# A change to a kernel

A Trainium2 kernel in Tile. Each change is traced through the code before it is run; then its result is given, and at the end why.

## The inputs

From the reference program:

~~~python
D_MODEL = 2048
BATCH = 1
SEQ = 256
DEPTH = 1
N_META = 16
BLOCK_Q = 128
D_MIX = D_MODEL
D_ATTN = D_MIX // 2
D_CONV = D_MIX - D_ATTN
ATTN_HEAD_DIM = 128
N_ATTN_HEADS = D_ATTN // ATTN_HEAD_DIM
CONV_GROUP_DIM = 128
N_CONV_GROUPS = D_CONV // CONV_GROUP_DIM
GROUP_DIM = 128
N_GROUPS = D_MIX // GROUP_DIM
CONV_WIDTH = 3
D_FF = -(-8 * D_MODEL // (3 * 256)) * 256
D_IN = 3 * D_ATTN + 3 * D_CONV + N_ATTN_HEADS
EPS = 1e-6
NEG = -1e30
GRID_W = 64
CTX_LEN = 256
MLA_HEADS = 8
MLA_NOPE = 128
MLA_ROPE = 64
MLA_V = 128
MLA_Q_RANK = 512
MLA_KV_RANK = 512
MLA_SCALE = (MLA_NOPE + MLA_ROPE) ** -0.5
ROPE_BASE = 10000.0
NA_HEADS = 4
NA_HEAD_DIM = 128
NA_KH = 8
NA_KW = 16
NA_SCALE = NA_HEAD_DIM ** -0.5
FN_GROUPS = 4
FN_CH = 128
MLA_WIDTH = MLA_HEADS * MLA_V
NA_WIDTH = NA_HEADS * NA_HEAD_DIM
FN_WIDTH = FN_GROUPS * FN_CH
MIX_WIDTH = MLA_WIDTH + NA_WIDTH + FN_WIDTH
IN_SPLITS = (MLA_Q_RANK, MLA_KV_RANK, MLA_ROPE, NA_WIDTH, NA_WIDTH, NA_WIDTH, FN_WIDTH)
def setup_inputs(seed=0):
    out = dict(first_inputs(seed))
    for name, value in second_inputs(seed + 1).items():
        if name != "x":
            out[name + "_2"] = value
    return out
def setup_inputs(seed=0):
    import zlib
    import numpy as np
    out = dict(_drawn_inputs(seed))
    spreads = {}
    factors = {'out_gain': 3.505,
     'norm_ffn': 4.808,
     'final_norm': 2.731,
     'g_attn_2': 8.0,
     'g_ffn_2': 4.315,
     'g_q_2': 8.0,
     'g_kv_2': 8.0,
     'na_rpb_2': 8.0,
     'conv_b_2': 4.97,
     'g_final_2': 2.781}
    for name, (base, spread) in spreads.items():
        noise = np.random.default_rng([zlib.crc32(name.encode()), seed]).standard_normal(out[name].shape)
        drawn = base * np.exp(spread * noise) if base else spread * noise
        out[name] = __import__('jax').numpy.asarray(drawn.astype(out[name].dtype))
    for name, factor in factors.items():
        out[name] = (out[name] * factor).astype(out[name].dtype)
    return out
~~~

## The kernel

This version passes the check below. Parts that the changes do not touch are left out, as marked.

~~~python
from contextlib import ExitStack
import numpy as np
import concourse.bacc as bacc
import concourse.bass as bass
import concourse.tile as tile
from concourse import mybir
from concourse.bass_utils import run_bass_kernel_spmd
F32 = mybir.dt.float32
F32R = mybir.dt.float32r
AF = mybir.ActivationFunctionType
ALU = mybir.AluOpType
AX = mybir.AxisListType
P = 128
D = 2048
KT = 16
S = 256
NM = 16
TX = S + NM
FF = 44
EPS = 1e-6
NEG = -1e30
NAS = 128 ** -0.5
MLAS = 192 ** -0.5
THIRDS = [(0, 16), (16, 30), (30, 44)]
MOD_PER_NS = 0.27e-3
LN_EXP = "natural_log_exp_and_others"
U = 8
BUFS = {
    "m0": 1, "m1": 1, "m2": 1, "m3": 1, "m4": 1, "m5": 1, "n4": 3, "s2a": 2, "s2b": 2, "s1a": 2, "s1b": 2,
    "s1c": 5, "gr": 2, "gv": 1, "gt": 1, "kr": 1, "nm": 2, "ll": 2, "mx": 2, "ca": 1, "cb": 1, "cc": 1,
}
PHASES = {"w1": 130, "w2": 264, "w3": 122, "w4": 264}
COLS = {}
def _cols():
    o = 0
    for name, n in (
        ("norm_mix", 16), ("out_gain", 16), ("norm_ffn", 16), ("final_norm", 16), ("g_attn", 16),
        ("g_ffn", 16), ("g_final", 16), ("g_q", 4), ("g_kv", 4), ("conv_w", 24), ("conv_w_2", 264),
        ("conv_b_2", 88), ("b_mod", 96), ("b_f", 1),
    ):
        COLS[name] = o
        o += n
    return o
NCOLS = _cols()
class Meter:
    def __init__(self, engine, cost):
        self.engine, self.cost, self.t = engine, cost, 0.0
    def __getattr__(self, name):
        f = getattr(self.engine, name)
        def call(*args, **kw):
            self.t += self.cost(name, args, kw)
            return f(*args, **kw)
        return call
def _free(ap):
    n = 1
    for x in ap.shape[1:]:
        n *= x
    return n
def _dve_cost(name, args, kw):
    out = args[0] if args else kw["out"]
    if name == "memset":
        return 0.0
    n = _free(args[1]) if name == "tensor_reduce" else _free(out)
    return 65 + n / (1.92 if name == "tensor_scalar" else 0.96)
def _pe_cost(name, args, kw):
    rhs = kw.get("rhs", args[1] if len(args) > 1 else None)
    n = _free(rhs)
    if name == "transpose":
        return 110.0
    if rhs.dtype == F32R:
        return 213.0 if n < 256 else 2 + n / 2.4
    return 8 + 4 * n / 2.4
class Stream:
    RAW = 4
    BUFS = 4
    LOOK = 3
    def __init__(self, nc, vector, ctx, tc, drams, hook):
# ... lines 78 to 80 left out
        self.raw_pool = ctx.enter_context(tc.tile_pool(name="wraw", bufs=self.RAW))
        self.w_pool = ctx.enter_context(tc.tile_pool(name="wsplit", bufs=self.BUFS))
# ... lines 83 to 87 left out
        self.raw = {}
        self.units = {}
    def load(self, n):
        while self.loaded < min(n, len(self.drams)):
            name, c = self.drams[self.loaded]
            t = self.raw_pool.tile([P, U, P], F32, tag="raw", name="raw")
            self.nc.sync.dma_start(out=t, in_=self.dr[name][c])
            self.raw[self.loaded] = t
            self.loaded += 1
    def prep(self, u):
        while self.prepped <= min(u, len(self.drams) - 1):
            v = self.prepped
            self.load(v + 1)
            src = self.raw.pop(v)
            wh = self.w_pool.tile([P, U, P], F32R, tag="wh", name="wh")
            wl = self.w_pool.tile([P, U, P], F32R, tag="wl", name="wl")
            self.nc.scalar.copy(wh, src)
            self.vector.tensor_tensor(wl, src, wh.bitcast(F32), op=ALU.subtract)
            self.units[v] = (wh, wl)
            self.units.pop(v - self.BUFS, None)
            self.load(v + 1 + self.RAW)
            self.prepped += 1
            self.hook()
    def take(self, key, look=None):
        u, i = divmod(self.pos, U)
        self.order[self.drams[u][0]].append(key)
        self.prep(u + (self.LOOK if look is None else look))
        self.pos += 1
        wh, wl = self.units[u]
        return wh, wl, i
    def pad(self):
        while self.pos % U:
            self.order[self.drams[self.pos // U][0]].append(None)
            self.pos += 1
def body(tc, d, ctx):
    nc = tc.nc
    V, A, T, G = Meter(nc.vector, _dve_cost), nc.scalar, Meter(nc.tensor, _pe_cost), nc.gpsimd
    const = ctx.enter_context(tc.tile_pool(name="const", bufs=1))
    big = ctx.enter_context(tc.tile_pool(name="big", bufs=1))
    scr = ctx.enter_context(tc.tile_pool(name="scr", bufs=1))
    pp = ctx.enter_context(tc.tile_pool(name="pp", bufs=3, space=bass.MemoryType.PSUM))
    ps2 = ctx.enter_context(tc.tile_pool(name="ps2", bufs=2, space=bass.MemoryType.PSUM))
    ps1 = ctx.enter_context(tc.tile_pool(name="ps1", bufs=1, space=bass.MemoryType.PSUM))
    tasks = []
    def tick():
        for g in list(tasks):
            try:
                next(g)
            except StopIteration:
                tasks.remove(g)
    def go(g):
        if next(g, tasks) is not tasks:
            tasks.append(g)
    def drain_until(act, k):
        while k not in act.done:
            tick()
    def drain():
        while tasks:
            tick()
    def pj():
        return pp.tile([P, 512], F32, tag="pj", name="pj")
    def st(shape, tag, dt=F32):
        return scr.tile(shape, dt, tag=tag, name=tag, bufs=BUFS[tag])
    MODW = 1024
# ... lines 152 to 156 left out
    modx = const.tile([P, 2, 96], F32, name="modx")
    modc = const.tile([P, 2, 32], F32, name="modc")
# ... lines 159 to 173 left out
    def mod_load():
        i = mod["i"]
        while mod["ld"] < min(i + 3, len(mod_list)) and mod_list[mod["ld"]][:2] == mod_list[i][:2]:
            mod_load_one()
# ... lines 178 to 203 left out
    def mod_one():
        next(mod["gen"], None)
    def hook():
        tick()
        V.t = max(V.t, T.t - 3000)
        if mod["on"] and mod["i"] < len(mod_list):
            while V.t + 1000 < T.t and mod["i"] < len(mod_list) and mod["n"] < (T.t - mod["t0"]) * MOD_PER_NS:
                t = V.t
                mod_one()
                if V.t == t:
                    break
                mod["n"] += 1
    ws = Stream(nc, V, ctx, tc, d, hook)
    cols = const.tile([P, NCOLS], F32, name="cols")
    A.preload_act_table_set(LN_EXP)
    nc.sync.dma_start(out=cols, in_=d["cols"])
    resid = const.tile([P, KT, TX], F32, name="resid")
    xr = resid[:, :, NM:TX]
    for g in range(4):
        nc.sync.dma_start(out=resid[:, 4 * g:4 * g + 4, :], in_=d["xT"][:, 4 * g:4 * g + 4, :])
        ws.load(g + 1)
    ident = const.tile([P, P], F32, name="ident")
    nc.sync.dma_start(out=ident, in_=d["ident"])
    ones = const.tile([P, P], F32, name="ones")
    V.memset(ones, 1.0)
    def col(name, i, n=1):
        o = COLS[name] + i
        return cols[:, o:o + n]
    class Act:
        def __init__(self, parts):
            self.parts = parts
            self.t = []
            self.done = set()
            for tl, n in parts:
                self.t += [(tl, i) for i in range(n)]
        def h(self, k, a=None, b=None):
            tl, i = self.t[k]
            return tl[:, i, 0, a:b]
        def l(self, k, a=None, b=None):
            tl, i = self.t[k]
            return tl[:, i, 1, a:b]
    def slots_a(n):
        return Act([
            (big.tile([P, 8, 2, n], F32R, tag="A1", name="A1"), 8),
            (big.tile([P, 4, 2, n], F32R, tag="A2a", name="A2a"), 4),
            (big.tile([P, 4, 2, n], F32R, tag="A2b", name="A2b"), 4),
        ])
    def slots_b(n):
        return Act([
            (big.tile([P, 8, 2, n], F32R, tag="B1", name="B1"), 8),
            (big.tile([P, 8, 2, n], F32R, tag="B2", name="B2"), 8),
        ])
    def split_from(act, k, src):
        h = act.h(k)
        A.copy(h, src)
        V.tensor_tensor(act.l(k), src, h.bitcast(F32), op=ALU.subtract)
        act.done.add(k)
    def mm3(out, tk, act, k, a, b, start, stop):
        wh, wl, i = tk
        assert k in act.done
        T.matmul(out, lhsT=wh[:, i, :], rhs=act.h(k, a, b), start=start, stop=False)
        T.matmul(out, lhsT=wh[:, i, :], rhs=act.l(k, a, b), start=False, stop=False)
        T.matmul(out, lhsT=wl[:, i, :], rhs=act.h(k, a, b), start=False, stop=stop)
    def proj(keys, act, ks, a, b, mid=None):
        pss = [pj() if i < 3 else ps2.tile([P, 512], F32, tag="S", name="S") for i in range(len(keys))]
        for n, k in enumerate(ks):
            for (w, c), ps in zip(keys, pss):
                mm3(ps[:, :b - a], ws.take((w, k, c)), act, k, a, b, n == 0, n == len(ks) - 1)
            if mid is not None:
                mid(n)
        return pss
    def proj_nat(w, act, nk, toks, c0, look=None, taken=None):
        pss = [pj() for _ in toks]
        for k in range(nk):
            if taken is None:
                tk = [ws.take((w, k, c0 + c)) for c in range(4)]
            else:
                tk = taken[k]
            wh, wl, i = tk[0]
            assert i % 4 == 0
            for t, ps in zip(toks, pss):
                xh, xl = act.h(k, P * t, P * t + P), act.l(k, P * t, P * t + P)
                T.matmul(ps, lhsT=xh, rhs=wh[:, i:i + 4, :], start=k == 0, stop=False)
                T.matmul(ps, lhsT=xh, rhs=wl[:, i:i + 4, :], start=False, stop=False)
                T.matmul(ps, lhsT=xl, rhs=wh[:, i:i + 4, :], start=False, stop=k == nk - 1)
        return pss
    def po(shape=(P, 512)):
        return ps1.tile(list(shape), F32, tag="po", name="po")
    def rsqrt(v, out):
        t = st([P, v.shape[-1]], "gt")
        A.activation(out, v, AF.Ln)
        A.activation(out, out, AF.Exp, scale=-0.5)
        A.activation(t, out, AF.Square)
        V.scalar_tensor_tensor(out=t, in0=t, scalar=-0.5, in1=v, op0=ALU.mult, op1=ALU.mult)
        V.scalar_tensor_tensor(out=out, in0=t, scalar=1.5, in1=out, op0=ALU.add, op1=ALU.mult)
    def rstd_of(ps, n, out):
        v = st([P, out.shape[-1]], "gv")
        V.tensor_scalar(v, ps, 1.0 / n, EPS, op0=ALU.mult, op1=ALU.add)
        rsqrt(v, out)
    h1 = slots_b(TX)
    acc = const.tile([P, 512], F32, name="acc")
    accs = st([P, TX], "s2b")
    def x_prep(k):
        g = col("norm_mix", k)
        h = h1.h(k)
        A.activation(h, resid[:, k, :], AF.Copy, scale=g)
        V.scalar_tensor_tensor(
            out=h1.l(k), in0=resid[:, k, :], scalar=g, in1=h.bitcast(F32), op0=ALU.mult, op1=ALU.subtract
        )
        h1.done.add(k)
        x = resid[:, k, :]
        if k == 0:
            G.tensor_tensor(acc[:, :TX], x, x, op=ALU.mult)
        elif k < 10:
            sq = st([P, TX], "s1c")
            G.tensor_tensor(sq, x, x, op=ALU.mult)
            G.tensor_tensor(acc[:, :TX], acc[:, :TX], sq, op=ALU.add)
        elif k == 10:
            A.activation(accs, x, AF.Square)
        else:
            sq = st([P, TX], "s1b")
            A.activation(sq, x, AF.Square)
            V.tensor_tensor(accs, accs, sq, op=ALU.add)
    rstds = st([P, 2, TX], "kr")
    rstd, rstd_sq = rstds[:, 0, :], rstds[:, 1, :]
    def x_stat():
        ps = po()
        T.matmul(ps[:, :TX], lhsT=ones, rhs=accs, start=True, stop=False)
        T.matmul(ps[:, :TX], lhsT=ones, rhs=acc[:, :TX], start=False, stop=True)
        rstd_of(ps[:, :TX], D, rstd)
        A.activation(rstd_sq, rstd, AF.Square)
    for k in range(KT):
        x_prep(k)
        if k in (0, 2, 5):
            ws.prep(ws.prepped)
    masks = st([P, 144 + TX], "cc")
    nc.sync.dma_start(out=masks, in_=d["masks"])
    mask0, mask1 = masks[:, 0:144], masks[:, 144:]
    sel = st([8, 8 * P], "ca")
    nc.sync.dma_start(out=sel, in_=d["sel"])
    csums = st([8, 2, 256 + TX], "cb")
    csum = [csums[:, 0, :], csums[:, 1, :]]
    V.memset(csums[:, :, 0:256], 0.0)
    y1 = slots_a(S)
    ALLK = list(range(KT))
    cs_box = {}
    def f_evac(ps):
        ft = st([8, 3, TX], "n4")
        fw = st([8, 2, TX], "n4")
        z, t, s = (ft[:, i, :] for i in range(3))
        w, q = fw[:, 0, :], fw[:, 1, :]
        V.tensor_tensor(z, ps[0:8, :TX], rstd[0:8, :], op=ALU.mult)
        V.tensor_scalar(z, z, col("b_f", 0)[0:8], None, op0=ALU.add)
        yield
        A.activation(t, z, AF.Abs)
        A.activation(t, t, AF.Tanh, scale=0.5)
        A.preload_act_table_set(LN_EXP)
        yield
        V.tensor_scalar(s, t, 3.0, None, op0=ALU.add)
        V.reciprocal(s, s)
        V.tensor_scalar(t, t, -1.0, 1.0, op0=ALU.mult, op1=ALU.add)
        V.tensor_tensor(s, s, t, op=ALU.mult)
        V.tensor_tensor(w, s, s, op=ALU.mult)
# ... lines 367 to 370 left out
        V.scalar_tensor_tensor(out=q, in0=q, scalar=1.0, in1=s, op0=ALU.add, op1=ALU.mult)
        V.tensor_scalar(z, z, 0.0, None, op0=ALU.min)
# ... lines 373 to 384 left out
    def gnorm(z, sq, j):
        yield
        yield
        yield
        ps = po()
        T.matmul(ps[:, :S], lhsT=ones, rhs=sq, start=True, stop=True)
        r = st([P, S], "gr")
        rstd_of(ps[:, :S], P, r)
        yield
        V.scalar_tensor_tensor(out=z, in0=z, scalar=col("out_gain", j), in1=r, op0=ALU.mult, op1=ALU.mult)
        split_from(y1, j, z)
    def attn1(h, q, hd):
        while "t" not in cs_box:
            yield
        for _ in range(4 if h == 0 else 2):
# ... lines 400 to 403 left out
        for i, n in ((0, 144), (1, TX)):
            ps = ps2.tile([P, 512], F32, tag="S", name="S")
# ... lines 406 to 408 left out
        tv = po()
        T.transpose(tv[:, 0:128], vt[:, 16:144], ident)
        T.transpose(tv[:, 128:256], vt[:, 144:272], ident)
        T.transpose(tv[0:16, 256:384], vt[:, 0:16], ident)
        vn = st([P, 384], "s2a")
        prob = []
        nm = st([P, 2], "nm")
        l = st([P, 2], "ll")
        for i, n in ((0, 144), (1, TX)):
            p = hd[:, 3 * TX:3 * TX + n] if i == 0 else hd[:, 2 * TX:3 * TX]
            V.tensor_tensor_reduce(
                p, sc[i][:, :n], mask0 if i == 0 else mask1, -1.0, -NEG * 10, ALU.add, ALU.min, nm[:, i:i + 1]
            )
            prob.append(p)
        A.copy(vn[:, 0:256], tv[:, 0:256])
        A.copy(vn[0:16, 256:384], tv[0:16, 256:384])
        for i, n in ((0, 144), (1, TX)):
            A.activation(
                prob[i], prob[i], AF.Exp, bias=nm[:, i:i + 1], scale=-1.0, accum_out=l[:, i:i + 1]
            )
        V.reciprocal(l, l)
# ... lines 430 to 433 left out
        t0 = ps2.tile([P, 512], F32, tag="T", name="T0")
        t1 = ps2.tile([P, 512], F32, tag="T", name="T1")
        T.transpose(t0[:, 0:128], prob[0][:, 16:144], ident)
        T.transpose(t0[:, 128:256], prob[1][:, 16:144], ident)
        T.transpose(t0[:, 256:384], prob[1][:, 144:272], ident)
        T.transpose(t1[0:16, 0:128], prob[0][:, 0:16], ident)
        T.transpose(t1[0:16, 128:256], prob[1][:, 0:16], ident)
        ptm = st([P, 512 + 128], "s2b")
        pt, pm = ptm[:, 0:384], ptm[0:16, 384:640]
        A.copy(pt, t0[:, :384])
        V.tensor_copy(pm, t1[0:16, :256])
        yield
        ps = po()
        T.matmul(ps[:, :S], lhsT=vn[:, 0:128], rhs=pt[:, 0:256], start=True, stop=False)
        T.matmul(ps[:, :S], lhsT=vn[0:16, 256:384], rhs=pm, start=False, stop=False)
        T.matmul(ps[:, 128:256], lhsT=vn[:, 128:256], rhs=pt[:, 256:384], start=False, stop=True)
        o = st([P, S], "s1b")
        sq = st([P, S], "s1c")
        A.copy(o, ps[:, :S])
        A.activation(sq, ps[:, :S], AF.Square)
        yield from gnorm(o, sq, h)
    def q_evac(ps):
        q = st([P, S], "s1a")
        V.scalar_tensor_tensor(out=q, in0=ps[:, :S], scalar=NAS, in1=rstd[:, NM:], op0=ALU.mult, op1=ALU.mult)
        return q
    def kv_evac(ps, t):
        V.tensor_tensor(t, ps[:, :TX], rstd, op=ALU.mult)
    def head_tile():
        return st([P, 4 * TX], "n4")
    def first_group():
        pss = [pj() for _ in range(3)]
        keys = [("w_in_f", 0), ("w_in", 0), ("w_in", 8)]
        rng = [(0, TX), (NM, TX), (0, TX)]
        for k in ALLK:
            for (w, c), (a, b), ps in zip(keys, rng, pss):
                mm3(ps[:, :b - a], ws.take((w, k, c)), h1, k, a, b, k == 0, k == KT - 1)
            if k == 13:
                x_stat()
        return pss
    pf, pq, pk = first_group()
    q = q_evac(pq)
    hd = head_tile()
    kv_evac(pk, hd[:, 0:TX])
    go(f_evac(pf))
    mod["on"] = True
    mod["t0"] = T.t
    for h in range(8):
        if h > 0:
            q = q_evac(proj([("w_in", h)], h1, ALLK, NM, TX)[0])
            hd = head_tile()
            kv_evac(proj([("w_in", 8 + h)], h1, ALLK, 0, TX)[0], hd[:, 0:TX])
        kv_evac(proj([("w_in", 16 + h)], h1, ALLK, 0, TX)[0], hd[:, TX:2 * TX])
        go(attn1(h, q, hd))
    def conv_mix(ps, gc, u, y, box, j):
        V.tensor_tensor(u, ps[:, :258], gc, op=ALU.mult)
        V.tensor_tensor(u, u, rstd_sq[:, 14:TX], op=ALU.mult)
        yield
        A.activation(y, u[:, 2:258], AF.Copy, scale=col("conv_w", 16 + j))
        yield
        V.scalar_tensor_tensor(out=y, in0=u[:, 1:257], scalar=col("conv_w", 8 + j), in1=y, op0=ALU.mult, op1=ALU.add)
        V.scalar_tensor_tensor(out=y, in0=u[:, 0:256], scalar=col("conv_w", j), in1=y, op0=ALU.mult, op1=ALU.add)
        V.tensor_tensor(y, y, rstd[:, NM:], op=ALU.mult)
        box.append(y)
    def conv_out(ps, box, j):
        while not box:
            yield
        y = box[0]
        z = st([P, S], "s1b")
        sq = st([P, S], "s1c")
        V.tensor_tensor(z, ps[:, :S], y, op=ALU.mult)
        yield
        A.activation(sq, z, AF.Square)
        yield from gnorm(z, sq, 8 + j)
    for j in range(8):
        ps = proj([("w_in", 32 + j)], h1, ALLK, 14, TX)[0]
        cv = st([P, 3, TX], "n4")
        gc, u, y = cv[:, 0, :258], cv[:, 1, :258], cv[:, 2, :S]
        A.copy(gc, ps[:, :258])
        box = []
        go(conv_mix(proj([("w_in", 40 + j)], h1, ALLK, 14, TX)[0], gc, u, y, box, j))
        go(conv_out(proj([("w_in", 24 + j)], h1, ALLK, NM, TX)[0], box, j))
    ws.pad()
    hf = slots_b(S)
    def acc_add(sq, first):
        if first:
            V.tensor_copy(acc[:, :S], sq)
        else:
            V.tensor_tensor(acc[:, :S], acc[:, :S], sq, op=ALU.add)
    def out1_evac(ps, j):
# ... lines 523 to 525 left out
        h = hf.h(j)
        sq = st([P, S], "s1c")
        A.activation(h, xr[:, j, :], AF.Copy, scale=g)
        A.activation(sq, xr[:, j, :], AF.Square)
        yield
        V.scalar_tensor_tensor(
            out=hf.l(j), in0=xr[:, j, :], scalar=g, in1=h.bitcast(F32), op0=ALU.mult, op1=ALU.subtract
        )
        hf.done.add(j)
        acc_add(sq, j == 0)
    def groups_first(n, first):
        yield list(range(first))
        for j in range(first, n):
            yield [j]
    mod["on"] = False
    for js in groups_first(KT, 5):
        mod["on"] = len(js) == 1
        mid = (lambda n: drain() if n == 14 else None) if len(js) > 1 else None
        pss = proj([("w_out", j) for j in js], y1, ALLK, 0, S, mid)
        for j, ps in zip(js, pss):
            go(out1_evac(ps, j))
    ws.pad()
    rf = st([P, S], "kr")
    def ffn1_stat():
        ps = po()
        T.matmul(ps[:, :S], lhsT=ones, rhs=acc[:, :S], start=True, stop=True)
        rstd_of(ps[:, :S], D, rf)
    def g_evac(ps, g):
        t = g["t"] = st([P, S], "s1b")
        V.tensor_tensor(t, ps[:, :S], rf, op=ALU.mult)
        yield
        A.activation(t, t, AF.Silu)
        yield
        V.tensor_tensor(t, t, rf, op=ALU.mult)
        g["done"] = True
    def u_evac(ps, g, act, i):
        while "done" not in g:
            yield
        g = g["t"]
        V.tensor_tensor(g, ps[:, :S], g, op=ALU.mult)
        yield
        h = act.h(i)
        A.copy(h, g)
        yield
        V.tensor_tensor(act.l(i), g, h.bitcast(F32), op=ALU.subtract)
        act.done.add(i)
    mod["ln"] = False
    act = slots_a(S)
    acc2 = acc
    def down1_evac(ps, j, last):
        V.tensor_tensor(xr[:, j, :], xr[:, j, :], ps[:, :S], op=ALU.add)
        if last:
            yield
            sq = st([P, 512], "s2a")
            A.activation(sq[:, 0:S], xr[:, j, :], AF.Square)
            A.activation(sq[:, S:], xr[:, j, :], AF.Square, scale=col("final_norm", j))
            yield
            if j == 0:
                V.tensor_copy(acc2, sq)
            else:
                V.tensor_tensor(acc2, acc2, sq, op=ALU.add)
    ctx_state = {}
    def mod_finish_a():
        for t, n in ((modx, 96), (modc, 32)):
            V.tensor_tensor(t[:, 0, 0:32], t[:, 0, 0:32], t[:, 1, 0:32], op=ALU.add)
            V.tensor_tensor(t[:, 0, 0:32], t[:, 0, 0:32], col("b_mod", 0, 32), op=ALU.add)
            V.scalar_tensor_tensor(
                out=t[:, 1, 0:16], in0=t[:, 0, 16:32], scalar=1.0, in1=col("g_attn", 0, 16),
                op0=ALU.add, op1=ALU.mult,
            )
    def mod_finish_b():
        V.tensor_tensor(modx[:, 0, 32:96], modx[:, 0, 32:96], modx[:, 1, 32:96], op=ALU.add)
        V.tensor_tensor(modx[:, 0, 32:96], modx[:, 0, 32:96], col("b_mod", 32, 64), op=ALU.add)
        V.scalar_tensor_tensor(
            out=modx[:, 1, 64:80], in0=modx[:, 0, 64:80], scalar=1.0, in1=col("g_ffn", 0, 16),
            op0=ALU.add, op1=ALU.mult,
        )
    def norm_group(src, r, gt, go_, sht, sho, dst, g):
        t = st([P, 4, S], "n4")
        rb = r.unsqueeze(1).to_broadcast([P, 4, S])
        V.tensor_tensor(t, src, rb, op=ALU.mult)
        yield
        for i in range(4):
            k = 4 * g + i
            A.activation(
                t[:, i, :], t[:, i, :], AF.Identity,
                scale=gt[:, go_ + k:go_ + k + 1], bias=sht[:, sho + k:sho + k + 1],
            )
            A.copy(dst.h(k), t[:, i, :])
# ... lines 615 to 619 left out
    def ctx_prep():
        mod_finish_a()
        ca = st([P, 4, S], "n4")
        for g in range(4):
            t = st([P, 4, S], "n4") if g else ca
            G.dma_start(out=t, in_=d["ctxT"][:, 4 * g:4 * g + 4, :])
            A.activation(t, t, AF.Square)
            if g:
                V.tensor_tensor(ca, ca, t, op=ALU.add)
            yield
        V.tensor_tensor(ca[:, 0:2, :], ca[:, 0:2, :], ca[:, 2:4, :], op=ALU.add)
        V.tensor_tensor(ca[:, 0, :], ca[:, 0, :], ca[:, 1, :], op=ALU.add)
        yield
        ps = po()
        T.matmul(ps[:, :S], lhsT=ones, rhs=ca[:, 0, :], start=True, stop=True)
        rc = st([P, S], "gr")
        rstd_of(ps[:, :S], D, rc)
        yield
        ch = slots_b(S)
        ctx_state["h"] = ch
        for g in range(4):
            t = st([P, 4, S], "n4")
            G.dma_start(out=t, in_=d["ctxT"][:, 4 * g:4 * g + 4, :])
            yield
            yield from norm_group(t, rc, modc[:, 1, :], 0, modc[:, 0, :], 0, ch, g)
    first = True
    for ti, (f0, f1) in enumerate(THIRDS):
        act.done.clear()
        lst = [(w, f) for f in range(f0, f1) for w in ("w_gate", "w_up")]
        g = None
        i = 0
        while i < len(lst):
            n = 5 if first else 1
            mid = (lambda n: ffn1_stat() if n == 8 else None) if first else None
            first = False
            keys = lst[i:i + n]
            pss = proj(keys, hf, ALLK, 0, S, mid)
            for (w, f), ps in zip(keys, pss):
                if w == "w_gate":
                    g = {}
                    go(g_evac(ps, g))
                else:
                    go(u_evac(ps, g, act, f - f0))
                if n > 1:
                    drain()
            i += n
        last = ti == 2
        if last:
            while mod["i"] < len(mod_list):
                mod_one()
            A.preload_act_table_set(LN_EXP)
            go(ctx_prep())
        for j in range(KT):
            ps = pj()
            for k in range(f0, f1):
                if k == f1 - 1 and j == 0:
                    drain_until(act, k - f0)
                mm3(ps[:, :S], ws.take(("w_down", k, j)), act, k - f0, 0, S, k == f0, k == f1 - 1)
            go(down1_evac(ps, j, last))
    ws.pad()
    mod_finish_b()
    xh = slots_a(S)
    def x2_norm():
        for _ in range(4):
            yield
        ps = po()
        T.matmul(ps, lhsT=ones, rhs=acc2, start=True, stop=True)
        r1 = st([P, S], "gr")
        r2 = st([P, S], "gr")
        v2 = st([P, S], "s1a")
        V.tensor_copy(v2, ps[:, S:])
        rstd_of(ps[:, :S], D, r1)
        yield
        t = st([P, S], "s1a")
        V.tensor_tensor(t, r1, r1, op=ALU.mult)
        V.tensor_tensor(t, t, v2, op=ALU.mult)
        rstd_of(t, D, r2)
        yield
        for g in range(4):
            for i in range(4):
                k = 4 * g + i
                V.scalar_tensor_tensor(
                    out=xr[:, k, :], in0=xr[:, k, :], scalar=col("final_norm", k), in1=r1,
                    op0=ALU.mult, op1=ALU.mult,
                )
            yield
            yield from norm_group(xr[:, 4 * g:4 * g + 4, :], r2, modx[:, 1, :], 0, modx[:, 0, :], 0, xh, g)
            yield
    kns = [st([P, 2, 512], "m%d" % i) for i in range(2)]
    vns = [st([P, 2, 512], "m%d" % i) for i in (2, 3)]
    kr = st([P, 512], "kr")
    ckvc = st([P, 4, S], "m4")
    def kn(h):
        return kns[h // 2][:, h % 2, :]
    def vn(t):
        return vns[t // 2][:, t % 2, :]
    ch = ctx_state["h"]
    dftl = st([P, 2, 2, S], "ca")
    G.dma_start(out=dftl, in_=d["dftl"])
    cb = st([P, 4, S], "cb")
    rope, wfn = cb[:, 0:2, :], cb[:, 2:4, :].rearrange("p a (b c) -> p (a b) c", c=P)
    G.dma_start(out=rope, in_=d["rope"])
    G.dma_start(out=wfn, in_=d["w_fnet"])
    cc = st([P, 3 * P], "cc")
    perm, dftc = cc[:, 0:P], cc[:, P:]
    G.dma_start(out=perm, in_=d["perm"])
    G.dma_start(out=dftc, in_=d["dftc"])
    tasks.append(x2_norm())
    def lat_norm(src, gain):
        sq = st([P, 4, S], "n4")
        A.activation(sq, src, AF.Square)
        yield
        V.tensor_tensor(sq[:, 0:2, :], sq[:, 0:2, :], sq[:, 2:4, :], op=ALU.add)
# ... lines 733 to 735 left out
        ps = po()
# ... lines 737 to 745 left out
        ps = proj([("kn", c)], ch, ALLK, 0, S)[0]
        A.copy(kn(c)[:, S:], ps[:, :S])
    for c in range(4):
        ps = proj([("ckv", c)], ch, ALLK, 0, S)[0]
        A.copy(ckvc[:, c, :], ps[:, :S])
    ps = proj([("kr", 0)], ch, ALLK, 0, S)[0]
    A.copy(kr[:, S:], ps[:, :S])
    for t, ps in enumerate(proj_nat("vn", ch, KT, (0, 1), 0)):
        A.copy(vn(2 + t), ps)
    go(lat_norm(ckvc, "g_kv"))
    mla_in = big.tile([P, 16, S], F32, tag="B1", name="mla_in")
    qn, fx, cq, ckv = (mla_in[:, 4 * i:4 * i + 4, :] for i in range(4))
    y2b = big.tile([P, 8, 2, S], F32R, tag="B2", name="y2b")
    def y2_split(tl, i, src):
        h = tl[:, i, 0, :]
        A.copy(h, src)
        V.tensor_tensor(tl[:, i, 1, :], src, h.bitcast(F32), op=ALU.subtract)
    def softmax_tail(prob, l):
        V.reciprocal(l, l)
        for i in range(2):
            V.tensor_scalar(prob[i], prob[i], l[:, i:i + 1], None, op0=ALU.mult)
    def pv(prob, vsl, tl, i, gap=2):
        pts = []
        for half in range(2):
            tp = ps2.tile([P, 512], F32, tag="T", name="T0")
# ... lines 771 to 782 left out
        for _ in range(gap):
            yield
        ps = po()
# ... lines 786 to 791 left out
    def na_head(h):
# ... lines 793 to 796 left out
        nm = st([P, 2], "nm")
        l = st([P, 2], "ll")
        prob = []
        for qi in range(2):
            ps = ps2.tile([P, 512], F32, tag="S", name="S")
# ... lines 802 to 810 left out
    def fourier(g):
        x = fx[:, g, :]
        ps = ps2.tile([P, 512], F32, tag="S", name="S")
# ... lines 814 to 818 left out
        ps = pj()
# ... lines 820 to 829 left out
        ps = ps2.tile([P, 512], F32, tag="T", name="T0")
        T.matmul(ps[:, :S], lhsT=wfn[:, g, :], rhs=sp, start=True, stop=True)
        y2_split(y2b, 4 + g, ps[:, :S])
    def seq(*gens):
        for g in gens:
            yield from g
            yield
    for c in range(4):
        ps = proj([("qn", c)], xh, ALLK, 0, S)[0]
        A.activation(qn[:, c, :], ps[:, :S], AF.Copy, scale=NAS)
    for c in range(4):
        ps = proj([("kn", c)], xh, ALLK, 0, S)[0]
        A.copy(kn(c)[:, :S], ps[:, :S])
    for t, ps in enumerate(proj_nat("vn", xh, KT, (0, 1), 0)):
# ... lines 844 to 846 left out
        ps = proj([("ckv", c)], xh, ALLK, 0, S)[0]
# ... lines 848 to 850 left out
        ps = proj([("cq", c)], xh, ALLK, 0, S)[0]
        A.copy(cq[:, c, :], ps[:, :S])
    go(lat_norm(cq, "g_q"))
    def rope_apply(dst, raw):
        ps = po()
        T.matmul(ps[:, :S], lhsT=perm, rhs=raw, start=True, stop=True)
        t = st([P, S], "s1c")
        V.tensor_tensor(t, ps[:, :S], rope[:, 1, :], op=ALU.mult)
        V.tensor_tensor(dst, raw, rope[:, 0, :], op=ALU.mult)
        V.tensor_tensor(dst, dst, t, op=ALU.add)
    ps = proj([("kr", 0)], xh, ALLK, 0, S)[0]
    A.copy(kr[:, :S], ps[:, :S])
    for c in range(4):
        ps = proj([("fx", c)], xh, ALLK, 0, S)[0]
# ... lines 865 to 869 left out
    ckvt = big.tile([P, 4, 2, 512], F32R, tag="A1", name="ckvn")
    cqt = big.tile([P, 4, 2, S], F32R, tag="A2a", name="cqn")
# ... lines 872 to 874 left out
    def half_split(tl, i, a, src):
        h = tl[:, i, 0, a:a + S]
        A.copy(h, src)
        V.tensor_tensor(tl[:, i, 1, a:a + S], src, h.bitcast(F32), op=ALU.subtract)
# ... lines 879 to 890 left out
        for _ in g:
            pass
    vm = [None, None]
    def v_half(g):
        tk = [[ws.take(("uv", k, 4 * g + c), look=2 if k > 1 else None) for c in range(4)] for k in range(4)]
        if g == 0:
            t0 = big.tile([P, 4, 512], F32, tag="A2b", name="vm0")
# ... lines 898 to 910 left out
    def tick_slow():
        for g in list(slow):
            if next(g, slow) is slow:
                slow.remove(g)
    def mla_head(h, q, qr, k):
        e = 64 * (h % 2)
        pr = st([P, 2, 512], "n4")
        mx = st([P, 2], "mx")
        nm = st([P, 2], "nm")
        l = st([P, 2], "ll")
        prob = []
        for qi in range(2):
            ps = ps2.tile([P, 512], F32, tag="S", name="S")
# ... lines 924 to 934 left out
    KQ = list(range(4))
    y2a_box["t"] = big.tile([P, 8, 2, S], F32R, tag="B1", name="y2a")
    qr = None
    v_half(0)
    for h in range(8):
# ... lines 940 to 945 left out
        ps = proj([("uqn", h)], cqn, KQ, 0, S)[0]
        q = st([P, S], "s1a")
        A.copy(q, ps[:, :S])
        ps = proj([("uk", h)], ckvn, KQ, 0, 512)[0]
        k_ = st([P, 512], "s2a")
        V.tensor_copy(k_, ps)
        if h % 2 == 0:
            rope_apply(qr, qr)
        tick_slow()
        slow.append(mla_head(h, q, qr, k_))
    ws.pad()
    y2 = Act([(y2a_box["t"], 8), (y2b, 8)])
    y2.done |= set(range(16))
    K2 = list(range(8, 16)) + list(range(8))
    hf2 = slots_a(S + 2)
    def out2_evac(ps, j):
        V.scalar_tensor_tensor(
            out=xr[:, j, :], in0=ps[:, :S], scalar=modx[:, 0, 32 + j:33 + j], in1=xr[:, j, :],
            op0=ALU.mult, op1=ALU.add,
        )
        yield
        sq = st([P, S], "s1c")
        g = modx[:, 1, 64 + j:65 + j]
        h = hf2.h(j, 0, S)
        A.activation(h, xr[:, j, :], AF.Copy, scale=g)
        A.activation(sq, xr[:, j, :], AF.Square)
        yield
        V.scalar_tensor_tensor(
            out=hf2.l(j, 0, S), in0=xr[:, j, :], scalar=g, in1=h.bitcast(F32), op0=ALU.mult, op1=ALU.subtract
        )
        hf2.done.add(j)
        acc_add(sq, j == 0)
    def shift_cols():
        for (tl, n), k0 in zip(hf2.parts, (0, 8, 12)):
            sh = modx[:, 0, 48 + k0:48 + k0 + n].unsqueeze(2).to_broadcast([P, n, 2])
            A.copy(tl[:, :, 0, S:S + 2], sh)
            V.tensor_tensor(tl[:, :, 1, S:S + 2], sh, tl[:, :, 0, S:S + 2].bitcast(F32), op=ALU.subtract)
    def out2_mid(n):
        if n in (1, 5, 9):
            tick_slow()
        if n == 9:
            assert not slow
    for js in groups_first(KT, 3):
        pss = proj([("w_out2", j) for j in js], y2, K2, 0, S, out2_mid if len(js) > 1 else None)
        if len(js) > 1:
            shift_cols()
        for j, ps in zip(js, pss):
            go(out2_evac(ps, j))
    ws.pad()
    rf2 = st([P, S], "gr")
    def ffn2_stat():
        ps = po()
        T.matmul(ps[:, :S], lhsT=ones, rhs=acc[:, :S], start=True, stop=True)
        rstd_of(ps[:, :S], D, rf2)
    act2 = slots_b(S)
    def conv_evac(ps, c, box):
        u = st([P, S], "s1c")
        s1 = st([P, 1], "nm")
        y = st([P, S], "s1b" if c < FF else "s1a")
        w = [col("conv_w_2", 88 * j + c) for j in range(3)]
        V.tensor_tensor(u, ps[:, :S], rf2, op=ALU.mult)
        A.copy(s1, ps[:, S:S + 1])
        yield
        A.activation(u, u, AF.Identity, bias=s1)
        A.activation(y, u, AF.Identity, scale=w[1], bias=col("conv_b_2", c))
        yield
        V.scalar_tensor_tensor(
            out=y[:, 1:], in0=u[:, 0:S - 1], scalar=w[0], in1=y[:, 1:], op0=ALU.mult, op1=ALU.add
        )
        V.scalar_tensor_tensor(
            out=y[:, :S - 1], in0=u[:, 1:S], scalar=w[2], in1=y[:, :S - 1], op0=ALU.mult, op1=ALU.add
        )
        yield
        if c < FF:
            A.activation(y, y, AF.Silu)
            box["g"] = y
            return
        V.tensor_tensor(y, y, box["g"], op=ALU.mult)
        yield
        i = box["i"]
        h = act2.h(i)
        A.copy(h, y)
        yield
        V.tensor_tensor(act2.l(i), y, h.bitcast(F32), op=ALU.subtract)
        act2.done.add(i)
    first = True
    for ti, (f0, f1) in enumerate(THIRDS):
        act2.done.clear()
        lst = [c for f in range(f0, f1) for c in (f, FF + f)]
        i = 0
        while i < len(lst):
            n = 5 if first else 1
            mid = (lambda n: ffn2_stat() if n == 8 else None) if first else None
            keys = [("w_up2", c) for c in lst[i:i + n]]
            pss = proj(keys, hf2, ALLK, 0, S + 2, mid)
            for (_, c), ps in zip(keys, pss):
                if c < FF:
                    box = {"i": c - f0}
                go(conv_evac(ps, c, box))
                if first:
                    drain()
            first = False
            i += n
        last = ti == 2
        for j in range(KT):
            ps = pj()
            for k in range(f0, f1):
                if k == f1 - 1 and j == 0:
                    drain_until(act2, k - f0)
                mm3(ps[:, :S], ws.take(("w_down2", k, j)), act2, k - f0, 0, S, k == f0, k == f1 - 1)
            V.scalar_tensor_tensor(
                out=xr[:, j, :], in0=ps[:, :S], scalar=modx[:, 0, 80 + j:81 + j], in1=xr[:, j, :],
                op0=ALU.mult, op1=ALU.add,
            )
            if last:
                if j == 0:
                    A.preload_act_table_set(LN_EXP)
                sq = st([P, S], "s1c")
                A.activation(sq, xr[:, j, :], AF.Square)
                acc_add(sq, j == 0)
                A.activation(xr[:, j, :], xr[:, j, :], AF.Copy, scale=col("g_final", j))
    ws.pad()
    ps = po()
    T.matmul(ps[:, :S], lhsT=ones, rhs=acc[:, :S], start=True, stop=True)
    r = st([P, S], "gr")
    rstd_of(ps[:, :S], D, r)
    for g in range(4):
        o = st([P, 4, S], "n4")
        V.tensor_tensor(o, xr[:, 4 * g:4 * g + 4, :], r.unsqueeze(1).to_broadcast([P, 4, S]), op=ALU.mult)
        nc.sync.dma_start(out=d["out"][:, 4 * g:4 * g + 4, :], in_=o)
    assert ws.pos == U * len(ws.drams)
    return ws.order
SHAPES = {
    "cols": [P, NCOLS], "xT": [P, KT, TX], "ctxT": [P, KT, S], "ident": [P, P], "masks": [P, 144 + TX],
    "sel": [8, 8 * P], "w_mod": [2, 96, P, 1024], "c_bc": [2, P, 1024],
    "cc_bc": [2, P, 1024], "perm": [P, P], "rope": [P, 2, S], "dftc": [P, 2 * P], "dftl": [P, 2, 2, S],
    "w_fnet": [P, 4, P], "na_bias": [4, P, 2, 512],
}
SHAPES.update({n: [c, P, U, P] for n, c in PHASES.items()})
def build():
    nc = bacc.Bacc("TRN2", target_bir_lowering=False, num_devices=1)
    d = {n: nc.dram_tensor(n, s, F32, kind="ExternalInput").ap() for n, s in SHAPES.items()}
    d["out"] = nc.dram_tensor("out", [P, KT, S], F32, kind="ExternalOutput").ap()
    with tile.TileContext(nc) as tc, ExitStack() as ctx:
        with tc.manual_schedule():
            order = body(tc, d, ctx)
    nc.finalize()
    return nc, order
def _colform(a):
    return np.ascontiguousarray(np.asarray(a).reshape(-1, P).T)
def _constants():
    c = {"ident": np.eye(P, dtype=np.float32)}
    qi = np.arange(P)
    m0 = np.zeros((P, 144), np.float32)
    m0[np.arange(144)[None, :] > qi[:, None] + NM] = NEG
    m1 = np.zeros((P, TX), np.float32)
    m1[np.arange(TX)[None, :] > qi[:, None] + NM + P] = NEG
    c["masks"] = np.concatenate([m0, m1], axis=1)
    sel = np.zeros((8, 8, P), np.float32)
    for h in range(8):
        sel[h, h] = -1.0
    c["sel"] = sel.reshape(8, 8 * P)
    perm = np.zeros((P, P), np.float32)
    for i in range(P):
        perm[i ^ 16, i] = 1.0
    c["perm"] = perm
    freqs = np.float32(10000.0) ** (-np.arange(16, dtype=np.float32) / np.float32(16))
    pos = np.arange(S)
    ang = np.zeros((64, S), np.float32)
    sgn = np.zeros((64, 1), np.float32)
    for i in range(64):
        p = pos // 64 if i < 32 else pos % 64
        ang[i] = p.astype(np.float32) * freqs[i % 16]
        sgn[i] = -1.0 if i % 32 < 16 else 1.0
    rp = np.stack([np.cos(ang), np.sin(ang) * sgn], axis=1).astype(np.float32)
    c["rope"] = np.concatenate([rp, rp], axis=0)
    k = np.arange(P)
    a = 2 * np.pi * (np.outer(k, k) % P) / P
    c["dftc"] = np.concatenate([np.cos(a), np.sin(a)], axis=1).astype(np.float32)
    t = np.arange(S)
    a = 2 * np.pi * (np.outer(t, t) % S) / S
    sc = 1.0 / np.sqrt(float(S * P))
    dl = np.stack([np.cos(a) * sc, -np.sin(a) * sc], axis=1)
    c["dftl"] = np.ascontiguousarray(dl.reshape(2, P, 2, S).transpose(1, 0, 2, 3)).astype(np.float32)
    return c
def _na_bias(rpb):
    q = np.arange(S)
    r, w = q // 64, q % 64
    start = np.clip(w - 8, 0, 64 - 16)
    inside = (w[None, :] >= start[:, None]) & (w[None, :] < start[:, None] + 16)
    rr = r[None, :] - r[:, None] + 7
    rc = np.where(inside, w[None, :] - w[:, None] + 15, 0)
    b = np.zeros((4, S, 512), np.float32)
    b[:, :, :S] = np.where(inside[None], rpb[:, rr, rc], np.float32(NEG))
    return np.ascontiguousarray(b.reshape(4, 2, P, 512).transpose(0, 2, 1, 3))
def kernel(
    x, meta, norm_mix, w_in, b_f, conv_w, out_gain, w_out, norm_ffn, w_gate, w_up, w_down,
    final_norm, c_2, ctx_2, c_ctx_2, w_mod_2, b_mod_2, g_attn_2, g_ffn_2, w_in_2, g_q_2, w_uq_2,
    g_kv_2, w_ukv_2, na_rpb_2, w_fnet_2, w_out_2, w_up_2, conv_w_2, conv_b_2, w_down_2,
    g_final_2,
):
    nc, order = build()
    n = lambda a: np.asarray(a)
    ins = _constants()
    cols = np.zeros((P, NCOLS), np.float32)
    for name, a in (
        ("norm_mix", norm_mix), ("out_gain", out_gain), ("norm_ffn", norm_ffn), ("final_norm", final_norm),
        ("g_attn", g_attn_2), ("g_ffn", g_ffn_2), ("g_final", g_final_2), ("g_q", g_q_2), ("g_kv", g_kv_2),
        ("conv_w", conv_w), ("conv_w_2", conv_w_2), ("conv_b_2", conv_b_2), ("b_mod", b_mod_2),
    ):
# ... lines 1156 to 1164 left out
    for nm, a in (("c_bc", c_2), ("cc_bc", c_ctx_2)):
# ... lines 1166 to 1196 left out
~~~

## The check

Each version is built for the chip and then run in the instruction-level simulator with its race detector on. The run must end, and the outputs must be finite and agree with the reference within bounds. A version can fail by a data race, a semaphore race, a deadlock, NaN or inf, wrong values, a read of memory that it has not written, or a refusal by the build. The simulator fills memory that was never written with NaN and refuses most reads of bytes that still belong to an earlier tile. Tile gives a tile its slot at its first write; tiles of one tag take their slots in the order in which the code first writes them, while other ready work may be reordered; a deadlock over slots is found when the kernel is built.

## Change 1, to the kernel above

~~~diff
--- before.py
+++ after.py
@@ -26,8 +26,8 @@
 LN_EXP = "natural_log_exp_and_others"
 U = 8
 BUFS = {
-    "m0": 1, "m1": 1, "m2": 1, "m3": 1, "m4": 1, "m5": 1, "n4": 3, "s2a": 2, "s2b": 2, "s1a": 2, "s1b": 2,
-    "s1c": 5, "gr": 2, "gv": 1, "gt": 1, "kr": 1, "nm": 2, "ll": 2, "mx": 2, "ca": 1, "cb": 1, "cc": 1,
+    "m0": 1, "m1": 1, "m2": 1, "m3": 1, "m4": 1, "m5": 1, "n4": 3, "s2a": 2, "s2b": 2, "s1a": 3, "s1b": 3,
+    "s1c": 5, "gr": 2, "gv": 1, "gt": 1, "kr": 1, "nm": 6, "ll": 2, "mx": 2, "ca": 1, "cb": 1, "cc": 1,
 }
 PHASES = {"w1": 130, "w2": 264, "w3": 122, "w4": 264}
 COLS = {}
@@ -272,6 +272,13 @@
             if mid is not None:
                 mid(n)
         return pss
+    def down(w, js, act, f0, f1):
+        pss = [pj() for _ in js]
+        for k in range(f0, f1):
+            drain_until(act, k - f0)
+            for j, ps in zip(js, pss):
+                mm3(ps[:, :S], ws.take((w, k, j)), act, k - f0, 0, S, k == f0, k == f1 - 1)
+        return pss
     def proj_nat(w, act, nk, toks, c0, look=None, taken=None):
         pss = [pj() for _ in toks]
         for k in range(nk):
@@ -315,13 +322,13 @@
         if k == 0:
             G.tensor_tensor(acc[:, :TX], x, x, op=ALU.mult)
         elif k < 10:
-            sq = st([P, TX], "s1c")
+            sq = st([P, TX], "s2a")
             G.tensor_tensor(sq, x, x, op=ALU.mult)
             G.tensor_tensor(acc[:, :TX], acc[:, :TX], sq, op=ALU.add)
         elif k == 10:
             A.activation(accs, x, AF.Square)
         else:
-            sq = st([P, TX], "s1b")
+            sq = st([P, TX], "n4")
             A.activation(sq, x, AF.Square)
             V.tensor_tensor(accs, accs, sq, op=ALU.add)
     rstds = st([P, 2, TX], "kr")
@@ -336,9 +343,9 @@
         x_prep(k)
         if k in (0, 2, 5):
             ws.prep(ws.prepped)
-    masks = st([P, 144 + TX], "cc")
-    nc.sync.dma_start(out=masks, in_=d["masks"])
-    mask0, mask1 = masks[:, 0:144], masks[:, 144:]
+    mask1 = st([P, TX], "cc")
+    nc.sync.dma_start(out=mask1, in_=d["mask"])
+    mask0 = mask1[:, P:]
     sel = st([8, 8 * P], "ca")
     nc.sync.dma_start(out=sel, in_=d["sel"])
     csums = st([8, 2, 256 + TX], "cb")
@@ -459,7 +466,7 @@
     def kv_evac(ps, t):
         V.tensor_tensor(t, ps[:, :TX], rstd, op=ALU.mult)
     def head_tile():
-        return st([P, 4 * TX], "n4")
+        return st([P, 3 * TX + 144], "n4")
     def first_group():
         pss = [pj() for _ in range(3)]
         keys = [("w_in_f", 0), ("w_in", 0), ("w_in", 8)]
@@ -575,15 +582,16 @@
     def down1_evac(ps, j, last):
         V.tensor_tensor(xr[:, j, :], xr[:, j, :], ps[:, :S], op=ALU.add)
         if last:
-            yield
-            sq = st([P, 512], "s2a")
-            A.activation(sq[:, 0:S], xr[:, j, :], AF.Square)
-            A.activation(sq[:, S:], xr[:, j, :], AF.Square, scale=col("final_norm", j))
-            yield
-            if j == 0:
-                V.tensor_copy(acc2, sq)
-            else:
-                V.tensor_tensor(acc2, acc2, sq, op=ALU.add)
+            for i, scale in enumerate((1.0, col("final_norm", j))):
+                yield
+                sq = st([P, S], "s1c")
+                A.activation(sq, xr[:, j, :], AF.Square, scale=scale)
+                yield
+                part = acc2[:, S * i:S * i + S]
+                if j == 0:
+                    V.tensor_copy(part, sq)
+                else:
+                    V.tensor_tensor(part, part, sq, op=ALU.add)
     ctx_state = {}
     def mod_finish_a():
         for t, n in ((modx, 96), (modc, 32)):
@@ -660,8 +668,6 @@
                     go(g_evac(ps, g))
                 else:
                     go(u_evac(ps, g, act, f - f0))
-                if n > 1:
-                    drain()
             i += n
         last = ti == 2
         if last:
@@ -669,18 +675,14 @@
                 mod_one()
             A.preload_act_table_set(LN_EXP)
             go(ctx_prep())
-        for j in range(KT):
-            ps = pj()
-            for k in range(f0, f1):
-                if k == f1 - 1 and j == 0:
-                    drain_until(act, k - f0)
-                mm3(ps[:, :S], ws.take(("w_down", k, j)), act, k - f0, 0, S, k == f0, k == f1 - 1)
-            go(down1_evac(ps, j, last))
+        for js in groups_first(KT, 3):
+            for j, ps in zip(js, down("w_down", js, act, f0, f1)):
+                go(down1_evac(ps, j, last))
     ws.pad()
     mod_finish_b()
     xh = slots_a(S)
     def x2_norm():
-        for _ in range(4):
+        for _ in range(5):
             yield
         ps = po()
         T.matmul(ps, lhsT=ones, rhs=acc2, start=True, stop=True)
@@ -998,6 +1000,20 @@
         T.matmul(ps[:, :S], lhsT=ones, rhs=acc[:, :S], start=True, stop=True)
         rstd_of(ps[:, :S], D, rf2)
     act2 = slots_b(S)
+    def down2_evac(ps, j, last):
+        V.scalar_tensor_tensor(
+            out=xr[:, j, :], in0=ps[:, :S], scalar=modx[:, 0, 80 + j:81 + j], in1=xr[:, j, :],
+            op0=ALU.mult, op1=ALU.add,
+        )
+        if last:
+            if j == 0:
+                A.preload_act_table_set(LN_EXP)
+            yield
+            sq = st([P, S], "s1c")
+            A.activation(sq, xr[:, j, :], AF.Square)
+            A.activation(xr[:, j, :], xr[:, j, :], AF.Copy, scale=col("g_final", j))
+            yield
+            acc_add(sq, j == 0)
     def conv_evac(ps, c, box):
         u = st([P, S], "s1c")
         s1 = st([P, 1], "nm")
@@ -1042,28 +1058,13 @@
                 if c < FF:
                     box = {"i": c - f0}
                 go(conv_evac(ps, c, box))
-                if first:
-                    drain()
             first = False
             i += n
         last = ti == 2
-        for j in range(KT):
-            ps = pj()
-            for k in range(f0, f1):
-                if k == f1 - 1 and j == 0:
-                    drain_until(act2, k - f0)
-                mm3(ps[:, :S], ws.take(("w_down2", k, j)), act2, k - f0, 0, S, k == f0, k == f1 - 1)
-            V.scalar_tensor_tensor(
-                out=xr[:, j, :], in0=ps[:, :S], scalar=modx[:, 0, 80 + j:81 + j], in1=xr[:, j, :],
-                op0=ALU.mult, op1=ALU.add,
-            )
-            if last:
-                if j == 0:
-                    A.preload_act_table_set(LN_EXP)
-                sq = st([P, S], "s1c")
-                A.activation(sq, xr[:, j, :], AF.Square)
-                acc_add(sq, j == 0)
-                A.activation(xr[:, j, :], xr[:, j, :], AF.Copy, scale=col("g_final", j))
+        for js in groups_first(KT, 3):
+            for j, ps in zip(js, down("w_down2", js, act2, f0, f1)):
+                go(down2_evac(ps, j, last))
+    drain()
     ws.pad()
     ps = po()
     T.matmul(ps[:, :S], lhsT=ones, rhs=acc[:, :S], start=True, stop=True)
@@ -1076,7 +1077,7 @@
     assert ws.pos == U * len(ws.drams)
     return ws.order
 SHAPES = {
-    "cols": [P, NCOLS], "xT": [P, KT, TX], "ctxT": [P, KT, S], "ident": [P, P], "masks": [P, 144 + TX],
+    "cols": [P, NCOLS], "xT": [P, KT, TX], "ctxT": [P, KT, S], "ident": [P, P], "mask": [P, TX],
     "sel": [8, 8 * P], "w_mod": [2, 96, P, 1024], "c_bc": [2, P, 1024],
     "cc_bc": [2, P, 1024], "perm": [P, P], "rope": [P, 2, S], "dftc": [P, 2 * P], "dftl": [P, 2, 2, S],
     "w_fnet": [P, 4, P], "na_bias": [4, P, 2, 512],
@@ -1096,11 +1097,9 @@
 def _constants():
     c = {"ident": np.eye(P, dtype=np.float32)}
     qi = np.arange(P)
-    m0 = np.zeros((P, 144), np.float32)
-    m0[np.arange(144)[None, :] > qi[:, None] + NM] = NEG
     m1 = np.zeros((P, TX), np.float32)
     m1[np.arange(TX)[None, :] > qi[:, None] + NM + P] = NEG
-    c["masks"] = np.concatenate([m0, m1], axis=1)
+    c["mask"] = m1
     sel = np.zeros((8, 8, P), np.float32)
     for h in range(8):
         sel[h, h] = -1.0
~~~

### Trace

1. The diff, hunk by hunk.
 - `BUFS`: `s1a` 2→3, `s1b` 2→3, `nm` 2→6.
 - New `down`: one `pj` tile per j, k outer, `drain_until` at each k.
 - `x_prep`: `sq` moves to `s2a` (k 1–9) and `n4` (k 11–15).
 - Masks: one `[P, TX]` tile, with `mask0 = mask1[:, P:]`.
 - `head_tile`: 4·TX → 3·TX+144 columns.
 - `down1_evac`: one `[P,512]` `s2a` tile becomes two `[P,S]` `s1c` tiles over more yields.
 - Both first FFN groups lose `drain()`.
 - Both down loops use groups of 3, then singles. `x2_norm` waits 5 yields. New `down2_evac`, then a final `drain()`.
 - Host side: `mask` replaces `masks`.

2. Space. Head tile columns were 1088, so `n4` was 4352 B; the largest is now `[P,4,S]`, 4096 B, saving 3·256 = 768. `s1c` goes from 1088 to 1024 B, times 5, saving 320. `cc` goes from 1664 to 1536, saving 128. `s1b` goes from 2·1088 to 3·1024, adding 896. `s1a` adds 1024. `nm` adds four small tiles, 128 B at 32 B each. Net growth is about 832 B. The mod tiles, the `m5` user and other left-out tiles prevent forming the total. The growth is small, but some risk of a refusal stays open.

3. Mask values. Is the slice the old m0? `m1` is NEG where column c > q + 16 + 128. Column 128+j gives j > q + 16, exactly the removed m0 condition. The slice is columns 128..271, 144 wide, as `sc[i][:, :n]` with n=144 needs. `d["mask"]` exists in `SHAPES` and `c["mask"]` is supplied, both `[P, 272]`. Equal.

4. Head tile. The accesses are `hd[:, 0:TX]`, `TX:2TX`, `2TX:3TX` and `3*TX:3*TX+144`. The last ends at 960, the new width. Some `attn1` lines are left out; the printed ones stay inside.

5. `x_prep` slots. Each `sq` is written and read within its own iteration, so two `s2a` slots and three `n4` slots are always released by instructions already issued. `accs` sits in `s2b`, not in the moved tags.

6. First FFN1 group without a drain. Keys are gate0, up0, gate1, up1, gate2; banks pj0, pj1, pj2, S0, S1. `g_evac` reads its bank at once and takes `s1b`: three tiles, three slots. u0 and u1 stop at `while "done" not in g`, leaving pj1 and S0 unread. Does the next projection block? up2 takes one `pj`; pj0 is already read, whether slots rotate or come from a free list. The 80 takes end on a unit boundary, so tick 1 comes at the first take: Silu for g0, g1, g2. Tick 2, eight takes later: g0 done, u0 reads pj1, g1 done, u1 reads S0, g2 done. u2 starts after that. gate3 brings ticks 3 and 4: the h copies, then the l writes. Only then does g3 ask for a fourth `s1b`, and all earlier ones are free. No wait points at a later instruction.

7. Steady FFN1. Each projection of 16 takes crosses two unit boundaries, so a gate is done when its up starts, and its `t` is finished during the next gate projection. Live `s1b` stays at one. Third one ends with f=15; `down` reaches k=15 after 45 takes, and `drain_until` covers any shortage.

8. `down` itself. Three `pj` accumulate in three banks, each with `start` at k=f0 and `stop` at f1-1. Each bank holds one group, so no `first_mm` clears another's bits. `go` runs every evacuation's bank read immediately, all three before the next single `pj` is written. Each weight tile is used right after its take, and keys are recorded in the new order. Totals per phase stay 1408 + 704 = 2112 takes = 264 units. The host packing in `kernel` is partly left out; the printed `order` follows each take.

9. `down1_evac`, last third, 14 k each. The third starts aligned: 768 + 672 + 448 takes. The group ends at take 42. Tick at 48: ev0–2 each write an `s1c` tile, 3 live. Tick at 56: they add, then ev3 writes one. Tick at 64: ev0–2 write their second tiles while ev3's is live, at most 4 of 5. Later singles arrive every 14 takes and each lives 4 ticks, so the count stays lower. In both halves ev0's `tensor_copy` precedes every add, because tasks run oldest first. For j=15 the last add is tick 4 after its `go`; `x2_norm` is queued behind it and reads `acc2` at its sixth step. The five yields close the lengthened evacuation.

10. First FFN2 group. Five `conv_evac` starts take five `s1c` and five `nm`; slots are 5 and 6. The remaining `out2_evac` tasks ended during the group's ten ticks. All five banks are read in the first step. Tick 1 writes y: `s1b` for ev0, ev2, ev4 (3 slots), `s1a` for ev1, ev3. Tick 2 makes the last reads of u. ev5 then takes a freed `s1c`. At tick 3 ev0 sets `box["g"]` before ev1 reads it, and ev5 writes the third `s1a`, which fits. Tick 4: h copies. Tick 5: l writes free ev1 and ev3; ev6 takes `s1b`, where ev0 and ev2 ended at tick 3. ev7 takes `s1a` at tick 7. It fits, with no spare slot at the peaks.

11. FFN2 down. The last up needs five ticks. With 14 k's, k=13 begins after 39 takes, with ticks at 0, 8, 16, 24, 32; `drain_until` guards the rest. The LN_EXP preload follows the group, when every Silu is issued. `down2_evac` squares xr before scaling it in place, and at most three or four `s1c` are live. Does the final statistic miss a pending add? `drain()` before `po()` closes that; the output multiply also follows the scaled xr.

12. Other operands: `scale=1.0` or a `[P,1]` column for Square is legal on ScalarE, and `acc2[:, S*i:S*i+S]` stays within 512. `groups_first` and `drain_until` are defined before use. Tile's tracking of the same tiles orders the cross-engine accesses.

13. Weighing. No ordering, slot or value fault follows from the printed lines. The riskiest new access is the first-group up bank left unread while the next projection starts; tick 2's `V.tensor_tensor(g, ps[:, :S], g, ...)` comes before any reuse of that slot. The residual doubt is the 832 B of growth against an unseen total. Forecast: the version should pass.

Verdict before the run: it passes the check (chance of passing: 87 in 100).

### Result

The version passed the check.

## Why change 1 passed

A near version deadlocked:

~~~text
DeadlockException: Deadlock detected!
Tile nm_19171 (needed by I-19174, InstTensorCopy from kernel.py::1023) is waiting for a slot of tag 'nm' (without tag= or offset=, a tile's tag is its name) of pool 'scr' (bufs=2); all of that tag's slots are held by nm_19161, nm_19166.
Tile raw_19190 (needed by I-19191, InstDMACopy from kernel.py::94) is waiting for a slot of tag 'raw' (without tag= or offset=, a tile's tag is its name) of pool 'wraw' (bufs=4); all of that tag's slots are held by raw_19044, raw_19074, raw_19104, raw_19134.
If the tiles on a line above must be live at the same time, raise bufs= for their tag or give some of them another tag.
  line 1148, in kernel: nc, order = build()
[cut]
~~~

From that version to this one (the hunks that bear on the fault; 5 others are left out):

~~~diff
--- before.py
+++ after.py
@@ -27,6 +27,6 @@
 U = 8
 BUFS = {
-    "m0": 1, "m1": 1, "m2": 1, "m3": 1, "m4": 1, "m5": 1, "n4": 3, "s2a": 2, "s2b": 2, "s1a": 2, "s1b": 3,
-    "s1c": 5, "gr": 2, "gv": 1, "gt": 1, "kr": 1, "nm": 2, "ll": 2, "mx": 2, "ca": 1, "cb": 1, "cc": 1,
+    "m0": 1, "m1": 1, "m2": 1, "m3": 1, "m4": 1, "m5": 1, "n4": 3, "s2a": 2, "s2b": 2, "s1a": 3, "s1b": 3,
+    "s1c": 5, "gr": 2, "gv": 1, "gt": 1, "kr": 1, "nm": 6, "ll": 2, "mx": 2, "ca": 1, "cb": 1, "cc": 1,
 }
 PHASES = {"w1": 130, "w2": 264, "w3": 122, "w4": 264}
~~~

The easiest place to break was the first FFN2 group, where `drain()` was removed. Its five `go(conv_evac(ps, c, box))` calls run back to back. Each issues `A.copy(s1, ps[:, S:S + 1])` into an `nm` tile. The last reader, `A.activation(u, u, AF.Identity, bias=s1)`, comes only after a `yield`, at the first tick of the next projection. Five `nm` tiles are therefore live, and `"nm": 6` holds them.

The near version has `"nm": 2` and the same missing drain. Its message shows an `nm` tile needed by I-19174, an InstTensorCopy, while nm_19161 and nm_19166 hold both slots. That is likely the third `A.copy(s1, ...)`: the reads that would free a slot stand later in the program. The `raw` line is likely a consequence, since `nc.scalar.copy(wh, src)`, one of the two reads that must end before a raw tile is released, queues behind that copy.

`"s1a": 3` guards a second place: at tick 3 the up of f=2 needs `s1a` while the two earlier ups keep theirs until tick 5. Two slots would likely deadlock there as well (not run alone). The rule is in the message: tiles of one tag that must be live together need that many `bufs`, or some of them need another tag.

On a chip. No chip run of this version is shown, and a pass in the simulator leaves that open.

The trace in hindsight. The forecast was right. Step 10 decided it: five `nm` of 6, three `s1b` of 3, three `s1a` of 3, five `s1c` of 5. Its "with no spare slot at the peaks" is false for `nm`, where one of six slots stays free. The other counts hold on recount: 832 B in step 2, width 960 in step 4, 2112 takes in step 8, four of five `s1c` in step 9.

Step 13 named the FFN1 bank as the riskiest access; the near run points at the `nm` slots. The result settles the space doubt of step 2 and the packing left open in step 8, for the build and the simulator. Steps 2, 4 and 8 touched left-out lines and said so.

To carry over. When a drain between generator starts is removed, count for each tag the tiles that all starts hold together before the first tick and at each later tick, then those still held when the next start's tiles are first written, and compare each count with `bufs`.
